# A change to a kernel

A Trainium2 kernel in raw Bass. Each change is traced through the code before it is run; then its result is given, and at the end why.

## The inputs

From the reference program:

~~~python
D_MODEL = 1024
BATCH = 1
SEQ = 256
DEPTH = 2
CHUNK = 64
Q_BLOCK = 128
EPS = 1e-6
HEAD_DIM = 64
FOX_HEADS = 8
FOX_W = FOX_HEADS * HEAD_DIM
SB_HEADS = 8
SB_W = SB_HEADS * HEAD_DIM
MLA_HEADS = 8
MLA_Q_RANK = 384
MLA_KV_RANK = 256
MLA_NOPE = 64
MLA_ROPE = 32
MLA_V = 64
MLA_W = MLA_HEADS * MLA_V
ROPE_BASE = 10000.0
N_BRANCH = 3
D_FF = -(-8 * D_MODEL // (3 * 256)) * 256
SPLIT_WIDTHS = (3 * FOX_W, FOX_HEADS, MLA_Q_RANK, MLA_KV_RANK, MLA_ROPE, 3 * SB_W, N_BRANCH * D_MODEL)
IN_WIDTH = int(sum(SPLIT_WIDTHS))
SPLIT_POINTS = [int(p) for p in np.cumsum(SPLIT_WIDTHS)[:-1]]
GRID_W = 64
CTX_LEN = 256
NEG_INF = -1e30
NA_HEADS = 8
NA_HEAD_DIM = 64
NA_WIDTH = NA_HEADS * NA_HEAD_DIM
NA_KH = 8
NA_KW = 16
SGU_GROUPS = 8
SGU_WIDTH = D_MODEL - NA_WIDTH
SGU_GROUP_DIM = SGU_WIDTH // SGU_GROUPS
SGU_CHUNK = 128
HYB_IN = 3 * NA_WIDTH + 2 * SGU_WIDTH
RET_HEADS = 8
RET_QK_DIM = D_MODEL // RET_HEADS
RET_V_DIM = 2 * RET_QK_DIM
RET_CHUNK = 128
D_FF_2 = 2816
def setup_inputs(seed=0):
    out = dict(first_inputs(seed))
    for name, value in second_inputs(seed + 1).items():
        if name != "x":
            out[name + "_2"] = value
    return out
def setup_inputs(seed=0):
    import zlib
    import numpy as np
    out = dict(_drawn_inputs(seed))
    spreads = {}
    factors = {'b_ada': 3.357,
     'g_mla_q': 8.0,
     'g_mla_kv': 4.997,
     'na_rpb_2': 27.712,
     'ffn_conv_b_2': 5.203,
     'sgu_b_2': 2.843}
    for name, (base, spread) in spreads.items():
        noise = np.random.default_rng([zlib.crc32(name.encode()), seed]).standard_normal(out[name].shape)
        drawn = base * np.exp(spread * noise) if base else spread * noise
        out[name] = __import__('jax').numpy.asarray(drawn.astype(out[name].dtype))
    for name, factor in factors.items():
        out[name] = (out[name] * factor).astype(out[name].dtype)
    return out
~~~

## The kernel

This version passes the check below. Parts that the changes do not touch are left out, as marked.

~~~python
from contextlib import ExitStack
import numpy as np
import concourse.bass as bass
from concourse import mybir
F32 = mybir.dt.float32
F32R = mybir.dt.float32r
BF16 = mybir.dt.bfloat16
I32 = mybir.dt.int32
ACT = mybir.ActivationFunctionType
ALU = mybir.AluOpType
AX = mybir.AxisListType
P = 128
T = 256
D = 1024
KD = D // P
DEPTH = 2
H = 8
DH = 64
W = H * DH
WT = W // P
N_BRANCH = 3
MLA_Q, MLA_KV, ROPE = 384, 256, 32
KQ, KKV = MLA_Q // P, MLA_KV // P
DFF = 2816
FT = DFF // P
EPS = 1e-6
NEG = -1e30
N_ADA = 6 * KD
N_COND = 3
ADA_EARLY = 2 * KD
ADA_SLOTS = 2
LOG_EXP_SET = 6
TILE = P
TILES_PER_PANEL = 8
PANEL = TILES_PER_PANEL * TILE
# ... lines 36 to 41 stand in the diff
PANELS_1 = -(-TILES_1 // TILES_PER_PANEL)
assert PANELS_1 % RING == 0
PAR1 = {}
for _name, _n in (("b_ada", N_ADA), ("g_mix", KD), ("g_ffn", KD), ("g_q", KQ), ("g_kv", KKV), ("b_fox", 1)):
    PAR1[_name] = (sum(n for _, n in PAR1.values()), _n)
N_PAR1 = sum(n for _, n in PAR1.values())
T2 = 2 * T
CONV = 3
GRID, WIN = 64, 16
# ... lines 51 to 58 left out
MISC = {}
for _name, _n in (("g_final", KD), ("gn_g", RVT), ("log_decay", 2 * H)):
    MISC[_name] = (sum(n for _, n in MISC.values()), _n)
N_MISC = sum(n for _, n in MISC.values())
# ... lines 63 to 68 left out
def shape_constants():
# ... lines 70 to 82 left out
    first = np.clip(p % GRID - WIN // 2, 0, GRID - WIN)
# ... lines 84 to 104 left out
def columns(arrays):
    at, out = 0, {}
# ... lines 107 to 122 left out
def tape_block1(i, l):
    w = i["w_in"][l]
    fox, mq, mkv = 3 * W, MLA_Q, MLA_KV
    at = np.cumsum([0, fox, H, mq, mkv, ROPE, 3 * W, 3 * D])
# ... lines 127 to 152 left out
def tape_block2(i, j):
# ... lines 154 to 161 left out
    w, w_out = stationary(i["ffn_w_in_2"][j]), i["ffn_w_out_2"][j]
    for c, (first, last) in enumerate(parts_of(j)):
# ... lines 164 to 182 left out
class Signal:
# ... lines 184 to 190 stand in the diff
    return b if rest == 0 and 0 <= b < N_BRANCH else None
# ... lines 192 to 210 left out
def order_block2():
    def ffn(j):
        o = [f"norm{2 + 2 * j}"]
        for c in range(len(parts_of(j))):
            o += [f"conv{j}_{f}_{n}" for f in made_before(j, c) for n in range(2)]
            o += [f"out{1 + 2 * j}_{c}_{f}" for f in range(KD)]
# ... lines 217 to 230 stand in the diff
    for i in range(H + 3):
# ... lines 232 to 240 left out
def two_blocks(nc, tape, ada_first_in, adas, consts, par1, cond_in, pos_in, x_in, par2_in, misc_in, ctx_in, bias_in,
# ... lines 242 to 245 left out
    ORDER = order_block1()
    GROUP = {name: g for g, name in enumerate(ORDER)}
    ORDER2 = order_block2()
    GROUP2 = {name: g for g, name in enumerate(ORDER2)}
    with ExitStack() as ctx:
        def sb(name, *shape, dt=F32):
            return ctx.enter_context(nc.sbuf_tensor(name, [P, *shape], dt))
        def semaphore(name):
            return ctx.enter_context(nc.semaphore(name))
        def signal(name, per_layer):
            return Signal(semaphore(name), per_layer)
        with nc.sbuf_tensor("ring", [P, RING, PANEL], F32) as ring:
# ... lines 258 to 261 left out
        cst = sb("cst", n_const)
        par1_all = sb("par1_all", DEPTH, N_PAR1)
        par = sb("par", N_PAR1)
        ada_sums = sb("ada_sums", N_ADA, 2)
# ... lines 266 to 270 left out
        par2 = sb("par2", DEPTH, N_PAR2)
        misc = sb("misc", N_MISC)
        gains = sb("gains", 4, 2, KD)
        ada_junk = sb("ada_junk", D, dt=BF16)
        ps = ctx.enter_context(nc.psum_tensor("ps", [P, BANKS, 512], F32))
        WORK = 26232
        with nc.sbuf_tensor("work", [P, WORK + (ADA_SLOTS + N_COND) * D], F32) as work:
# ... lines 278 to 287 left out
        def place(*shape):
            a = -(-taken[0] // ALIGN) * ALIGN
            taken[0] = a + int(np.prod(shape))
            assert taken[0] <= work.shape[1], taken[0]
            return a
        def at(a, *shape):
            return shaped(work[:, a:a + int(np.prod(shape))], shape)
        def at_r(a, *shape):
# ... lines 296 to 298 left out
            with ExitStack() as held:
                if a:
                    held.enter_context(nc.sbuf_tensor(f"before_part{parts[0]}", [P, a], F32))
                t = held.enter_context(nc.sbuf_tensor(f"part{parts[0]}", [P, n], F32R))
            return shaped(t[:, 0:n], shape)
        def carve(*shape):
            return at(place(*shape), *shape)
# ... lines 306 to 315 left out
        def par2_of(j, name, a=0, n=None):
            first, width = PAR2[name]
            return par2[:, j, first + a:first + a + (width if n is None else n)]
        def misc_of(name):
            first, width = MISC[name]
            return misc[:, first:first + width]
        ada_at = WORK
        cond = at(ada_at, N_COND, D)
        ada_slots = at(ada_at + N_COND * D, ADA_SLOTS, D)
        xt = x[:, :, 0:T]
        sq = x[:, :, T:T2]
# ... lines 327 to 350 left out
        rstds = [carve(T), keys[:, 0, 0:T], keys[:, 1, 0:T]]
# ... lines 352 to 357 left out
        ada_first = at(0, ADA_EARLY, D)
# ... lines 359 to 361 left out
        rstd2 = carve(T2)
        ln_sum, ln_var, ln_rstd = carve(4), carve(4), carve(4)
        na_max, na_sum, na_recip = carve(2 * H, 2), carve(2 * H, 2), carve(2 * H, 2)
        U2 = place(2, KD, T2)
# ... lines 366 to 380 stand in the diff
        hidden2 = [carve_pair(HIDDEN_2, T2), pair(BASE2, FT, T)]
        wide_conv = carve(3, 2, T2)
        assert taken[0] <= WIDE_Y
# ... lines 384 to 409 left out
        thin_y = at(DECAY, KD, T)
        late_sq = at(DECAY + 8 * T, KD, T)
        landed = [semaphore(f"panel_landed{s}") for s in range(RING)]
        rounded = semaphore("panel_rounded")
# ... lines 414 to 420 stand in the diff
        prep = signal("prep", 14)
        ada_early = signal("ada_early", ADA_EARLY)
        ADA_LATE = N_ADA - ADA_EARLY
        ada_made = signal("ada_made", ADA_LATE + 2 * ADA_EARLY)
        group_done = signal("group_done", len(ORDER))
        mod_made = signal("mod_made", 5)
        squared = signal("squared", 2 * KD)
        log_mean = signal("log_mean", 4)
        rstd_made = signal("rstd_made", 4)
        scaled = signal("scaled", 2 * KD)
# ... lines 431 to 465 left out
        x_mixed = signal("x_mixed", KD)
        ffn_soft = signal("ffn_soft", 3 * FT)
        ffn_prod = signal("ffn_prod", FT)
# ... lines 469 to 475 stand in the diff
            FREED[f"fox_qk{f}"], FREED[f"sb_qk{f}"] = (qk_made, f), (qk_made, 2 * WT + f)
        for n, branch in enumerate(("fox", "sb", "mla")):
            for b in range(2):
                FREED[f"{branch}_v{b}"] = (v_made, 2 * n + b)
# ... lines 480 to 485 left out
        for s in range(STEPS):
            FREED[f"gate{s}"], FREED[f"pv{s}"] = (gate_soft, 3 * s), (y_made, s)
            FREED[f"score{s}"] = (masked, s) if s < 2 * H else (keep_made, s - 2 * H)
            FREED[f"keys{s}"] = (keys_made, s) if s < 2 * H else (stick_log, s - 2 * H)
# ... lines 490 to 496 stand in the diff
            return ps[:, GROUP[name] % BANKS]
        def done(name, l):
            return group_done(GROUP[name], l)
        NORMS, POSTS = 5, 4
# ... lines 501 to 506 left out
        scaled2 = signal("scaled2", NORMS * KD)
# ... lines 508 to 513 left out
        y2_scaled = signal("y2_scaled", POSTS * KD)
# ... lines 515 to 530 left out
        gelu_made = signal("gelu_made", 4)
# ... lines 532 to 609 left out
        def halves_of(m):
            return ((slice(0, T), 0), (slice(T, T2), 1)) if m < 4 else ((slice(0, T), 0),)
        wide_sq, wide_y = at(WIDE_SQ, KD, T2), at(WIDE_Y, KD, T2)
        SQ_OF = [at(WIDE_SQ, KD, T), at(SGU, KD, T2), wide_sq, wide_sq, late_sq]
        Y_OF = [wide_y, wide_y, thin_y, thin_y]
# ... lines 615 to 626 left out
        READ, READ2 = {}, {}
        block = ctx.enter_context(nc.Block())
        @block.sync
        def _(sp):
# ... lines 631 to 641 left out
        def _(pool):
# ... lines 643 to 648 left out
        def _(pe):
            tile_at = [0]
            base = [0]
            def take(n):
                panel, first = divmod(tile_at[0], TILES_PER_PANEL)
# ... lines 654 to 658 left out
                cols = slice(first * TILE, (first + n) * TILE)
# ... lines 660 to 671 left out
            def stream(dsts, blocks):
                n = len(blocks[0])
                last = []
# ... lines 675 to 688 left out
            with pe.Fori(0, DEPTH) as l:
                base[0] = l * PANELS_1
                uk = pairs(u_r, u_l, KD)
                def open_bank(name):
                    g = GROUP[name]
                    if g >= BANKS:
                        freed, n = FREED[ORDER[g - BANKS]]
                        pe.wait_ge(*freed(n, l))
                    return bank(name)
                def stat(name, parts):
                    dst = open_bank(name)[:, 0:T]
                    for k, (sig, n, part) in enumerate(parts):
# ... lines 701 to 708 left out
                def values(branch, src_r, src_l, n_k):
                    names = [f"{branch}_v{b}" for b in range(2)]
                    blocks = [pairs(src_r, src_l, n_k, slice(b * P, (b + 1) * P)) for b in range(2)]
                    for mm in stream([open_bank(n) for n in names], blocks):
                        mm.then_inc(group_done.sem, 1)
                    READ[names[-1]] = tile_at[0] // TILES_PER_PANEL
                pe.wait_ge(loaded["cst"], 16)
# ... lines 716 to 782 left out
                def weighted_values(s):
# ... lines 784 to 792 left out
                    cols = slice(h * DH, (h + 1) * DH)
# ... lines 794 to 819 left out
            def open2(name):
                g = GROUP2[name]
                if g >= BANKS:
                    freed, n = FREED2[ORDER2[g - BANKS]]
# ... lines 824 to 891 left out
            def na_by_keys(n):
                for q in range(2):
                    pe.wait_ge(*na_probs_made(2 * n + q))
                    if q == 0 or n < H:
                        dst = open2(f"na_keys{na_part(n, q)}")
                    for k in range(4 if n < H else 2):
                        c = k * P if n < H else k * T + q * P
                        mm = pe.transpose(dst[:, c:c + P], na_probs[:, n % 3, q, k * P:(k + 1) * P], const("ident"))
                    if q == 1 or n < H:
                        mm.then_inc(group2_done.sem, 1)
            def na_values(n):
                h, r = n % H, slice(64 * (n % 2), 64 * (n % 2) + 64)
                dst = open2(f"na_pv{n}")[r, 0:T]
                pe.wait_ge(*na_keys_made(na_part(n, 1 if n < H else 0)))
                if n == 0:
                    pe.wait_ge(*na_v_made(3))
                ks = range(4) if n < H else range(2)
                for k in ks:
# ... lines 910 to 922 stand in the diff
                project2(f"out0_0_{f}", pairs(branches_r, branches_l, KD))
            stat2("post0", y2_squared, 0, YSQ_OF[0], T2)
            feed_forward2(0)
            assert tile_at[0] == TILES_2[0]
# ... lines 927 to 978 left out
        def _(act):
# ... lines 980 to 988 left out
            def sigmoid(dst, src, sig, n, *l):
                act.activation(dst, src, ACT.Exp, scale=-1.0).then_inc(sig.sem, 1)
                act.wait_ge(*sig(3 * n, *l))
                act.activation(dst, dst, ACT.Ln, bias=1.0).then_inc(sig.sem, 1)
# ... lines 993 to 1000 stand in the diff
            act.dma_start(par2[:, :, :], par2_in).then_inc(loaded["par2"], 16)
            act.dma_start(misc[:, :], misc_in).then_inc(loaded["misc"], 16)
            act.wait_ge(loaded["cond"], 16)
            sigmoid(cond_e, cond, prep_act, 0)
            act.wait_ge(*prep(9))
# ... lines 1006 to 1010 left out
            with act.Fori(0, DEPTH) as l:
                layer = l
                base[0] = l * PANELS_1
                def finished(name):
# ... lines 1015 to 1023 stand in the diff
                        act.activation(u_r[:, k, :], sq[:, k, :], ACT.Identity, bias=mod[:, shift * KD + k, 0:1])\
# ... lines 1025 to 1037 left out
                def load_ada(t):
                    if t >= ADA_SLOTS:
# ... lines 1040 to 1047 stand in the diff
                act.activation(fox_l[0:H, :], bank("fox_f")[0:H, 0:T], ACT.Abs, bias=par_of("b_fox")[0:H, :])\
                    .then_inc(fox_soft.sem, 1)
# ... lines 1050 to 1056 left out
                for f in range(KQ + KKV):
                    act.wait_ge(*done(f"lat{f}", l))
                    act.activation(latent[:, f, :], bank(f"lat{f}")[:, 0:T], ACT.Copy).then_inc(lat_made.sem, 1)
                    act.activation(sq[:, f, :], bank(f"lat{f}")[:, 0:T], ACT.Square).then_inc(lat_sq.sem, 1)
# ... lines 1061 to 1168 left out
                act.activation(dst, dst, ACT.Exp, scale=-0.5).then_inc(rstd2_made.sem, 1)
            def load_ada2(t):
# ... lines 1171 to 1176 stand in the diff
                    act.wait_ge(*ready(k))
                    act.activation(SQ_OF[m][:, k, 0:n], x[:, k, 0:n], ACT.Square).then_inc(squared2.sem, 1)
                inverse_rms2(f"norm{m}", rstd2[:, 0:n])
                if chunk is None:
                    return
                for k in range(KD):
                    act.wait_ge(*scaled2(m * KD + k))
                    for cols, c in halves_of(m):
                        a = act.activation(u2_r[:, k, cols], SQ_OF[m][:, k, cols], ACT.Identity,
                                           bias=mod[:, chunk * KD + k, c:c + 1])
                    a.then_inc(u2_round.sem, 1)
            def outputs(m, c, n_parts):
                for f in range(KD):
# ... lines 1190 to 1192 left out
                    src = bank2(name)[:, 0:n]
                    if c == 0:
                        act.activation(Y_OF[m][:, f, :], src, ACT.Copy).then_inc(y2_copied.sem, 1)
                    if c == n_parts - 1:
                        if c > 0:
                            act.wait_ge(*y2_added((c - 1) * KD + f))
                            src = Y_OF[m][:, f, :]
# ... lines 1200 to 1203 left out
            def feed_forward2(j, beside):
# ... lines 1205 to 1207 left out
                def mids(f):
                    for half in range(2):
                        at = half * FT + f
# ... lines 1211 to 1224 left out
                def round_hidden(f):
                    g = j * FT + f
                    act.wait_ge(*conv_whole(g))
                    if f >= slots:
                        part = [c for c, (a, b) in enumerate(parts_of(j)) if a <= f - slots < b][0]
                        act.wait_ge(*done2(f"out{1 + 2 * j}_{part}_{KD - 1}"))
                    act.activation(h_r[:, f % slots, :], raw[:, f % 2, :], ACT.Copy).then_inc(hidden2_round.sem, 1)
                for c, (first, last) in enumerate(parts_of(j)):
# ... lines 1233 to 1237 left out
                            round_hidden(f - 1)
# ... lines 1239 to 1252 stand in the diff
                act.wait_ge(*done2(f"na_qk{f}"))
# ... lines 1254 to 1259 stand in the diff
                    act.wait_ge(*gelu_made(c - 2))
                act.activation(t, part, ACT.Square).then_inc(gelu_sq.sem, 1)
# ... lines 1262 to 1267 left out
            for half, name in enumerate(("sgu_g", "sgu_u")):
                for f in range(4):
                    act.wait_ge(*done2(f"{name}{f}"))
                    act.activation(sgu_in[:, WT + f if half == 0 else f, :], bank2(f"{name}{f}"), ACT.Copy)\
# ... lines 1272 to 1277 stand in the diff
                    for b in range(4):
                        act.wait_ge(*ln_steps(2 + b))
                        act.activation(sgu_t[:, b // 2, (b % 2) * W:(b % 2 + 1) * W], sgu_in[:, WT + b, :], ACT.Square,
                                       accum_out=ln_var[:, b:b + 1]).then_inc(ln_sq.sem, 1)
                    act.wait_ge(*ln_sq(3))
# ... lines 1283 to 1289 stand in the diff
            for t in range(WT):
                act.wait_ge(*mix_whole(t))
                act.activation(branches_r[:, WT + t, :], mix_t[:, t % 2, :], ACT.Copy).then_inc(mix2_round.sem, 1)
            def na_softmax(n):
                p = na_probs[:, n % 3]
                for q in range(2):
                    if q == 0 or n < H:
# ... lines 1297 to 1300 left out
                        src = bank2(f"na_score{part}")
                        if n < H:
                            act.activation(p[:, q, T:T2], src[:, T:T2], ACT.Copy).then_inc(na_copied.sem, 1)
# ... lines 1304 to 1306 left out
                for q in range(2):
                    act.wait_ge(*na_max_made(na_part(n, q if n < H else 0)))
                    cols = slice(0, T2 if n < H else T)
# ... lines 1310 to 1321 stand in the diff
                        act.wait_ge(*done2(name))
                        if n < H:
                            act.activation(na_keys[:, n % 2, :, q * P:(q + 1) * P],
                                           bank2(name).rearrange("p (k q) -> p k q", k=4), ACT.Copy).then_inc(na_keys_made.sem, 1)
# ... lines 1326 to 1333 stand in the diff
                                   bank2(f"na_pv{n}")[r, 0:T], ACT.Copy).then_inc(na_y_round.sem, 1)
            for t in range(ADA_LATE, ADA_LATE + 4):
                load_ada2(t)
# ... lines 1337 to 1343 left out
            act.dma_start(ret_mask, mask_in).then_inc(loaded["mask"], 16)
            norm_in(3, lambda k: x2_made(KD + k), 0)
            act.wait_ge(*u2_made(3 * KD - 1))
            act.dma_start(ret_dist, dist_in).then_inc(loaded["dist"], 16)
# ... lines 1348 to 1352 left out
            for c in range(4):
                for b in range(4):
                    act.wait_ge(*done2(f"ret_v{c}_{b}"))
# ... lines 1356 to 1415 left out
        def _(dve):
# ... lines 1417 to 1428 left out
            pos, ang, kk = rope_0[:, 0, :], rope_0[:, 1, :], rope_c[:, :]
            dve.wait_ge(loaded["pos"], 16)
            dve.wait_ge(loaded["cst"], 16)
            dve.tensor_copy(rope_s[:, :], pos.bitcast(I32)).then_inc(prep.sem, 1)
            dve.wait_ge(*prep(0))
            dve.tensor_scalar(ang, rope_s[:, :], const("inv_freq"), None, ALU.mult).then_inc(prep.sem, 1)
            dve.wait_ge(*prep(1))
            dve.tensor_scalar(kk, ang, 1.0 / turn, whole, ALU.mult, ALU.add).then_inc(prep.sem, 1)
            dve.wait_ge(*prep(2))
            dve.tensor_scalar(kk, kk, whole, None, ALU.subtract).then_inc(prep.sem, 1)
            for n, part in enumerate((part1, part2, part3)):
                dve.wait_ge(*prep(3 + n))
                dve.scalar_tensor_tensor(ang, kk, -part, ang, ALU.mult, ALU.add).then_inc(prep.sem, 1)
            dve.wait_ge(*prep(6))
# ... lines 1443 to 1462 stand in the diff
                before = const("before").unsqueeze(1).to_broadcast([P, 2, P])
                def diagonals(t):
                    return t.rearrange("p (a b) -> p a b", b=P)[:, 0:3:2, :]
                def ada(t):
# ... lines 1467 to 1474 left out
                def modulation(first, last, n):
                    dve.tensor_tensor(mod[:, first:last, 0], ada_sums[:, first:last, 0], par_of("b_ada")[:, first:last], ALU.add)\
                        .then_inc(mod_made.sem, 1)
                    dve.wait_ge(*mod_made(n, l))
                def gain(dst, g, chunk, n):
                    dve.scalar_tensor_tensor(dst[:, :], mod[:, chunk * KD:(chunk + 1) * KD, 0], 1.0, par_of(g),
# ... lines 1481 to 1490 stand in the diff
                def values(n, branch, dst):
                    for b in range(2):
                        dve.wait_ge(*done(f"{branch}_v{b}", l))
                        dve.tensor_copy(dst[:, b, :], bank(f"{branch}_v{b}")).then_inc(v_made.sem, 1)
                def rotate(n, straight, swapped, dst):
# ... lines 1496 to 1502 left out
                    dve.tensor_tensor(dst, rope_t[:, 0, :], rope_t[:, 1, :], ALU.add).then_inc(rope_made.sem, 1)
                dve.tensor_copy(par[:, :], par1_all[:, bass.ds(l, 1), :].rearrange("p a n -> p (a n)"))\
                    .then_inc(mod_made.sem, 1)
                dve.wait_ge(*mod_made(0, l))
# ... lines 1507 to 1535 left out
                def logits(s):
                    b, h = divmod(s, H)
                    src = bank(f"score{s}")[:, 0:3 * P]
# ... lines 1539 to 1618 left out
                for f in range(KD):
                    dve.wait_ge(*done(f"w_out{f}", l))
                    dve.scalar_tensor_tensor(xt[:, f, :], bank(f"w_out{f}")[:, 0:T], mod[:, 2 * KD + f, 0:1], xt[:, f, :],
                                             ALU.mult, ALU.add).then_inc(x_mixed.sem, 1)
                dve.wait_ge(*rstd_made(3, l))
                dve.wait_ge(*x_mixed(KD - 1, l))
# ... lines 1625 to 1628 left out
                for f in range(FT):
# ... lines 1630 to 1639 left out
                    if f < ADA_EARLY:
                        ada(ADA_LATE + f)
                hidden_rest(FT - 1)
# ... lines 1643 to 1649 stand in the diff
                for c in range(n_cond):
                    n = ada2_last(t) - (n_cond - 1 - c)
# ... lines 1652 to 1657 stand in the diff
                    .then_inc(mod2_made.sem, 1)
                dve.wait_ge(*mod2_made(10 * j + n))
            def gain2(j, n, last):
                chunk = (1, 2, 4, 5)[n]
                for c in range(2):
                    m, g = mod[:, chunk * KD:(chunk + 1) * KD, c], par2_of(j, "norm_g", n * KD, KD)
                    if n % 2 == 0:
                        a = dve.scalar_tensor_tensor(gains[:, n, c, :], m, 1.0, g, ALU.add, ALU.mult)
                    else:
                        a = dve.tensor_tensor(gains[:, n, c, :], m, g, ALU.mult)
                    a.then_inc(mod2_made.sem, 1)
# ... lines 1669 to 1686 stand in the diff
                                                     u2_r[:, k, cols].bitcast(F32), ALU.add, ALU.subtract)
                    a.then_inc(u2_made.sem, 1)
# ... lines 1689 to 1700 stand in the diff
                n, conv, raw = (T2, wide_conv, wide_h) if j == 0 else (T, thin_conv, thin_h)
# ... lines 1702 to 1704 left out
                def taps(f):
                    for half in range(2):
                        g = 2 * (j * FT + f) + half
                        at = half * FT + f
                        src = bank2(f"conv{j}_{f}_{half}")[:, 0:n].rearrange("p (s t) -> p s t", s=spans)
                        dst = conv[:, half, f % 2, :].rearrange("p (s t) -> p s t", s=spans)
                        dve.wait_ge(*conv_mid(g))
                        dve.scalar_tensor_tensor(dst[:, :, 1:T], src[:, :, 0:T - 1], par2_of(j, "conv_w", at, 1),
                                                 dst[:, :, 1:T], ALU.mult, ALU.add).then_inc(conv_left.sem, 1)
                        dve.wait_ge(*conv_left(g))
                        dve.scalar_tensor_tensor(dst[:, :, 0:T - 1], src[:, :, 1:T], par2_of(j, "conv_w", 4 * FT + at, 1),
                                                 dst[:, :, 0:T - 1], ALU.mult, ALU.add).then_inc(conv_made.sem, 1)
# ... lines 1717 to 1733 left out
                for c, (first, last) in enumerate(parts_of(j)):
# ... lines 1735 to 1744 left out
                    if c > 0:
                        for f in range(KD):
                            name, y = f"out{1 + 2 * j}_{c}_{f}", Y_OF[1 + 2 * j][:, f, :]
                            dve.wait_ge(*done2(name))
                            dve.wait_ge(*(y2_copied(KD + f) if c == 1 else y2_added((c - 2) * KD + f)))
# ... lines 1750 to 1756 stand in the diff
            norm_in(1, 0, 0)
            dve.wait_ge(loaded["na"], 16 * 3)
# ... lines 1759 to 1762 left out
            def gelu(c):
                part, t = gelu_part(c), sgu_t[:, c % 2, :]
                dve.wait_ge(*gelu_sq(c))
                dve.tensor_scalar(t, t, 0.044715, 1.0, ALU.mult, ALU.add).then_inc(gelu_poly.sem, 1)
                dve.wait_ge(*gelu_poly(c))
# ... lines 1768 to 1774 stand in the diff
            dve.tensor_reduce(ln_sum, gating, AX.X, ALU.add).then_inc(ln_steps.sem, 1)
            dve.wait_ge(*ln_steps(0))
            dve.tensor_scalar(ln_sum, ln_sum, 1.0 / W, None, ALU.mult).then_inc(ln_steps.sem, 1)
# ... lines 1778 to 1781 left out
            dve.wait_ge(*ln_root(1))
# ... lines 1783 to 1790 stand in the diff
                s = mix_t[:, t % 2, :]
                if t >= 2:
                    dve.wait_ge(*mix2_made(t - 2))
                dve.tensor_tensor(s.rearrange("p (b q) -> p b q", b=4), bank2(f"mix{t}").rearrange("p (b q) -> p b q", b=4),
                                  sgu_b[:, t, :].unsqueeze(1).to_broadcast([P, 4, P]), ALU.add).then_inc(mix_biased.sem, 1)
# ... lines 1796 to 1819 left out
            def na_normalise(n):
                p = na_probs[:, n % 3]
                cols = slice(0, T2 if n < H else T)
                dve.wait_ge(*na_exp(2 * n + 1))
                dve.reciprocal(na_recip[:, n, :], na_sum[:, n, :]).then_inc(na_recips.sem, 1)
                dve.wait_ge(*na_recips(n))
# ... lines 1826 to 1839 stand in the diff
                    rest(branches_l[r, h // 2, cols], bank2(f"na_pv{n}")[r, 0:T], branches_r[r, h // 2, cols])\
                        .then_inc(na_y_made.sem, 1)
            dve.wait_ge(*ada2_made(ada2_last(ADA_LATE - 1)))
            modulation2(0, ADA_EARLY, N_ADA, 3)
# ... lines 1844 to 1855 left out
            dve.wait_ge(*y2_scaled(2 * KD - 1))
            dve.wait_ge(*ada2_made(ada2_last(ADA_LATE + N_ADA - 1)))
# ... lines 1858 to 1931 left out
def kernel(**inputs):
# ... lines 1933 to 1937 left out
    par1 = np.zeros((P, DEPTH, N_PAR1), np.float32)
# ... lines 1939 to 1944 left out
    par2 = np.zeros((P, DEPTH, N_PAR2), np.float32)
# ... lines 1946 to 1950 left out
    misc = np.concatenate([feature_major(i["g_final"]), feature_major(i["ret_gn_g_2"][0]),
# ... lines 1952 to 1981 left out
~~~

## The check

Each version is built for the chip and then run in the instruction-level simulator with its race detector on. The run must end, and the outputs must be finite and agree with the reference within bounds. A version can fail by a data race, a semaphore race, a deadlock, NaN or inf, wrong values, a read of memory that it has not written, or a refusal by the build. The simulator fills memory that was never written with NaN and refuses most reads of bytes that still belong to an earlier tile.

## Change 1, to the kernel above

~~~diff
--- before.py
+++ after.py
@@ -36,6 +36,7 @@
 RING = 7
 BANKS = 8
 SIGMAS = 11
+LAG = 2
 STEPS = N_BRANCH * H
 TILES_1 = (KD + 3 * 4 * KD + KQ * KD + KKV * KD + 2 * KD + 3 * 4 * KD + (4 + 2 + 2) * KQ + 8 * KKV
            + 3 * KD * KD + 3 * KD * WT + KD * KD + 2 * FT * KD + KD * FT)
@@ -184,7 +185,7 @@
     def __init__(self, sem, per_layer):
         self.sem, self.per_layer = sem, per_layer
     def __call__(self, n, layer=0):
-        assert 0 <= n < self.per_layer
+        assert 0 <= n < 2 * self.per_layer
         return self.sem, layer * self.per_layer + n + 1
 def branch_at(i):
     b, rest = divmod(i - H - 2, H)
@@ -217,14 +218,14 @@
         return o + [f"post{1 + 2 * j}"]
     o = ["norm0", "norm1"] + [f"na_qk{f}" for f in range(2 * WT)] + [f"sgu_g{b}" for b in range(4)]
     o += [f"sgu_u{f}" for f in range(WT)] + [f"na_v{b}" for b in range(4)] + [f"mix{t}" for t in range(WT)]
-    for i in range(2 * H + 2):
+    for i in range(2 * H + 3):
         if i < 2 * H:
             o += [f"na_score{2 * i + q}" for q in range(2)] if i < H else [f"na_score{H + i}"]
-        n = i - 1
+        n = i - 2
         if 0 <= n < 2 * H:
             o += [f"na_keys{2 * n + q}" for q in range(2)] if n < H else [f"na_keys{H + n}"]
-        if i >= 2:
-            o.append(f"na_pv{i - 2}")
+        if i >= 3:
+            o.append(f"na_pv{i - 3}")
     o += [f"out0_0_{f}" for f in range(KD)] + ["post0"] + ffn(0)
     o += ["norm3"] + [f"ret_qk{f}" for f in range(2 * H)] + [f"ret_v{c}_{b}" for c in range(4) for b in range(4)]
     o += [f"ret_g{f}" for f in range(RVT)]
@@ -366,15 +367,17 @@
         u2_r, u2_l = pair(U2, KD, T2)
         branches_r, branches_l = u2_r, u2_l
         BASE2 = taken[0]
-        na_qk, na_v = carve(2 * WT, T2), carve(4, W)
+        na_qk = carve(2 * WT, T2)
+        NA_V = place(4, W)
+        na_v = at(NA_V, 4, W)
         sgu_w, sgu_b = carve(H, P), carve(WT, P)
         na_bias = carve(2, H, T)
         SGU = place(2 * WT, T2)
         sgu_in = at(SGU, 2 * WT, T2)
-        sgu_t = ada_slots.rearrange("p a n -> p (a n)").rearrange("p (a n) -> p a n", a=2)
+        sgu_t = at(NA_V, 2, 2 * W)
         assert SGU + 10 * T2 <= WORK
         na_probs, na_keys = at(SGU, 3, 2, T2), at(SGU + 6 * T2, 2, 4, T)
-        mix_t = sgu_t[:, :, 0:T2]
+        mix_t = carve(2, T2)
         WIDE_SQ, WIDE_Y = BASE2, BASE2 + 12 * D
         assert WIDE_Y + KD * T2 <= WORK and BASE2 + 9 * D < SGU
         taken[0] = BASE2
@@ -414,7 +417,7 @@
         parted = semaphore("panel_parted")
         panel_used = semaphore("panel_used")
         ada_landed = [semaphore(f"ada_landed{s}") for s in range(ADA_SLOTS)]
-        loaded = {n: semaphore(f"loaded_{n}") for n in ("cst", "par1", "cond", "ada", "pos", "x", "par2", "misc", "ctx", "na",
+        loaded = {n: semaphore(f"loaded_{n}") for n in ("cst", "par1", "cond", "ada0", "ada1", "ada2", "ada3", "pos", "x", "par2", "misc", "ctx", "na",
                                                         "axial", "dist", "mask")}
         stored = semaphore("stored")
         prep_act = signal("prep_act", 5)
@@ -469,7 +472,7 @@
         ffn_whole = signal("ffn_whole", FT)
         hidden_round = signal("hidden_round", FT)
         hidden_made = signal("hidden_made", FT)
-        x_done = signal("x_done", KD)
+        x_ready = signal("x_ready", KD)
         FREED = {"stat_mix": (log_mean, 0), "fox_f": (fox_low, 0), "k_rope": (rope_mul, 0), "k_swap": (rope_mul, 1),
                  "stat_q": (log_mean, 1), "stat_kv": (log_mean, 2), "stat_ffn": (log_mean, 3)}
         for f in range(2 * WT):
@@ -490,7 +493,7 @@
         for f in range(KD):
             for b in range(3):
                 FREED[f"branch{b}_{f}"] = (gated_made, b * KD + f)
-            FREED[f"w_out{f}"], FREED[f"down{f}"] = (x_mixed, f), (x_done, f)
+            FREED[f"w_out{f}"], FREED[f"down{f}"] = (x_mixed, f), (x_ready, KD + f)
         for f in range(FT):
             FREED[f"ffn_gate{f}"], FREED[f"ffn_up{f}"] = (ffn_prod, f), (ffn_whole, f)
         def bank(name):
@@ -910,13 +913,13 @@
                     mm = pe.matmul(dst, lhsT=na_v[:, k if n < H else 2 + k, h * DH:(h + 1) * DH], rhs=na_keys[:, n % 2, k, :],
                                    start=(k == 0), stop=(k == ks[-1]))
                 mm.then_inc(group2_done.sem, 1)
-            for i in range(2 * H + 2):
+            for i in range(2 * H + 3):
                 if i < 2 * H:
                     na_scores(i)
-                if 0 <= i - 1 < 2 * H:
-                    na_by_keys(i - 1)
-                if i >= 2:
-                    na_values(i - 2)
+                if 0 <= i - 2 < 2 * H:
+                    na_by_keys(i - 2)
+                if i >= 3:
+                    na_values(i - 3)
             pe.wait_ge(*na_y_made(2 * H - 1))
             pe.wait_ge(*mix2_made(WT - 1))
             for f in range(KD):
@@ -993,8 +996,10 @@
                 act.wait_ge(*sig(3 * n + 1, *l))
                 act.activation(dst, dst, ACT.Exp, scale=-1.0).then_inc(sig.sem, 1)
             act.dma_start(cond.rearrange("p a n -> p (a n)"), cond_in.partition_broadcast(P)).then_inc(loaded["cond"], 16)
-            act.dma_start(ada_first, ada_first_in).then_inc(loaded["ada"], 16)
             act.dma_start(xt, x_in).then_inc(loaded["x"], 16)
+            for q in range(4):
+                some = slice(q * ADA_EARLY // 4, (q + 1) * ADA_EARLY // 4)
+                act.dma_start(ada_first[:, some, :], ada_first_in[:, some, :]).then_inc(loaded[f"ada{q}"], 16)
             act.dma_start(cst[:, :], consts).then_inc(loaded["cst"], 16)
             act.dma_start(par1_all[:, :, :], par1).then_inc(loaded["par1"], 16)
             act.dma_start(rope_0[:, 0, :].bitcast(I32), pos_in.partition_broadcast(P)).then_inc(loaded["pos"], 16)
@@ -1015,9 +1020,6 @@
                     act.wait_ge(*done(name, l))
                     if name in READ:
                         round_panels(READ[name] + RING)
-                def squares(src):
-                    for k in range(KD):
-                        act.activation(sq[:, k, :], src[:, k, :], ACT.Square).then_inc(squared.sem, 1)
                 def shifted(n, shift):
                     for k in range(KD):
                         act.wait_ge(*scaled(n * KD + k, l))
@@ -1040,8 +1042,9 @@
                         act.wait_ge(*ada_made(ada_last(t - ADA_SLOTS), l))
                     act.dma_start(ada_slot(t), adas[bass.ds(l * N_ADA + t, 1), :, :].rearrange("a p n -> p (a n)"))\
                         .then_inc(ada_landed[t % ADA_SLOTS], 16)
-                act.wait_ge(*mod_made(2, l))
-                squares(xt)
+                for k in range(KD):
+                    act.wait_ge(*x_ready(k, l))
+                    act.activation(sq[:, k, :], xt[:, k, :], ACT.Square).then_inc(squared.sem, 1)
                 inverse_rms(0, "stat_mix", D)
                 shifted(0, 0)
                 act.wait_ge(*done("fox_f", l))
@@ -1171,6 +1174,9 @@
                 if t >= ADA_SLOTS:
                     act.wait_ge(*ada2_made(ada2_last(t - ADA_SLOTS)))
                 act.dma_start(ada_slot(t), adas[DEPTH * N_ADA + t]).then_inc(ada_landed[t % ADA_SLOTS], 16)
+            def load_ada2_pair(n):
+                load_ada2(2 * n)
+                load_ada2(2 * n + 1)
             def norm_in(m, ready, chunk):
                 n = T if m in (0, 4) else T2
                 for k in range(KD):
@@ -1239,14 +1245,14 @@
                     if last == FT:
                         round_hidden(FT - 1)
                     outputs(1 + 2 * j, c, len(parts_of(j)))
-            act.wait_ge(*x_done(KD - 1, DEPTH - 1))
+            act.wait_ge(*x_ready(KD - 1, DEPTH))
             act.dma_start(x[:, :, T:T2], ctx_in).then_inc(loaded["ctx"], 16)
             act.dma_start(na_bias, bias_in).then_inc(loaded["na"], 16)
             act.dma_start(sgu_w, sgu_w_in).then_inc(loaded["na"], 16)
             act.dma_start(sgu_b, sgu_b_in).then_inc(loaded["na"], 16)
             act.dma_start(rope_c[:, :], axial[:, 0, :]).then_inc(loaded["axial"], 16)
             act.dma_start(rope_s[:, :], axial[:, 1, :]).then_inc(loaded["axial"], 16)
-            norm_in(0, lambda k: x_done(k, DEPTH - 1), None)
+            norm_in(0, lambda k: x_ready(k, DEPTH), None)
             act.wait_ge(loaded["ctx"], 16)
             norm_in(1, lambda k: scaled2(k), 0)
             for f in range(2 * WT):
@@ -1254,6 +1260,7 @@
                 act.activation(na_qk[:, f, :], bank2(f"na_qk{f}"), ACT.Copy, scale=DH ** -0.5 if f < WT else 1.0)\
                     .then_inc(na_qk_made.sem, 1)
                 finished2(f"na_qk{f}")
+                load_ada2_pair(f)
             def gelu(c):
                 part, t = gelu_part(c), sgu_t[:, c % 2, :]
                 if c >= 2:
@@ -1272,6 +1279,7 @@
                         .then_inc(sgu_copied.sem, 1)
                     finished2(f"{name}{f}")
                     if f % 2 == 1:
+                        load_ada2_pair(2 * WT + 2 * half + f // 2)
                         act.wait_ge(*sgu_copied(4 * half + f))
                         gelu(2 * half + f // 2)
                 if half == 0:
@@ -1283,7 +1291,9 @@
                     act.activation(ln_rstd, ln_var, ACT.Ln, scale=1.0 / W, bias=const("eps")).then_inc(ln_root.sem, 1)
                     act.wait_ge(*ln_root(0))
                     act.activation(ln_rstd, ln_rstd, ACT.Exp, scale=-0.5).then_inc(ln_root.sem, 1)
+            act.wait_ge(*gelu_made(3))
             for b in range(4):
+                load_ada2_pair(2 * WT + 4 + b)
                 act.wait_ge(*done2(f"na_v{b}"))
                 act.activation(na_v[:, b, :], bank2(f"na_v{b}"), ACT.Copy).then_inc(na_v_made.sem, 1)
                 finished2(f"na_v{b}")
@@ -1310,12 +1320,10 @@
                     act.activation(p[:, q, cols], p[:, q, cols], ACT.Exp, bias=na_max[:, n, q:q + 1],
                                    accum_out=na_sum[:, n, q:q + 1]).then_inc(na_exp.sem, 1)
             act.wait_ge(*mix2_made(WT - 1))
-            for i in range(2 * H + 2):
+            for i in range(2 * H + 3):
                 if i < 2 * H:
-                    load_ada2(2 * i)
-                    load_ada2(2 * i + 1)
                     na_softmax(i)
-                n = i - 1
+                n = i - 2
                 if 0 <= n < 2 * H:
                     for q in range(2 if n < H else 1):
                         name = f"na_keys{na_part(n, q)}"
@@ -1326,8 +1334,8 @@
                         else:
                             act.activation(na_keys[:, n % 2, 0:2, :], bank2(name).rearrange("p (k q) -> p k q", k=2), ACT.Copy)\
                                 .then_inc(na_keys_made.sem, 1)
-                if i >= 2:
-                    n = i - 2
+                if i >= 3:
+                    n = i - 3
                     h, r = n % H, slice(64 * (n % 2), 64 * (n % 2) + 64)
                     act.wait_ge(*done2(f"na_pv{n}"))
                     act.activation(branches_r[r, h // 2, 0:T] if n < H else branches_r[r, h // 2, T:T2],
@@ -1443,20 +1451,22 @@
             dve.tensor_scalar(pos, ang, 3.1415925, -3.1415925, ALU.min, ALU.max).then_inc(prep.sem, 1)
             dve.wait_ge(*prep(7))
             dve.tensor_scalar(ang, pos, 0.5, None, ALU.mult).then_inc(prep.sem, 1)
-            dve.memset(ada_sums[:, :, :], 0.0).then_inc(prep.sem, 1)
+            dve.memset(ada_sums[:, :, 0:1], 0.0).then_inc(prep.sem, 1)
+            dve.wait_ge(*prep(9))
+            dve.wait_ge(loaded["x"], 16)
+            dve.memset(ada_sums[:, :, 1:2], 0.0).then_inc(x_ready.sem, KD)
             dve.wait_ge(*prep_act(2))
             dve.tensor_tensor(cond, cond, cond_e, ALU.mult).then_inc(prep.sem, 1)
             dve.wait_ge(*prep(10))
             for t in range(ADA_EARLY):
                 ada_product(ada_first[:, t, :], ada_sums[:, t, 0:1], cond[:, 0, :], ada_early,
-                            ada_early(t - 1) if t else None, (loaded["ada"], 16))
+                            ada_early(t - 1) if t else None, (loaded[f"ada{t * 4 // ADA_EARLY}"], 16))
             dve.wait_ge(*prep_act(4))
             dve.tensor_tensor(rope_c[:, :], rope_c[:, :], rope_c[:, :], ALU.mult).then_inc(prep.sem, 1)
             dve.wait_ge(*prep(11))
             dve.tensor_scalar(rope_c[:, :], rope_c[:, :], -2.0, 1.0, ALU.mult, ALU.add).then_inc(prep.sem, 1)
             dve.tensor_scalar(rope_s[:, :], rope_s[:, :], const("rope_sign"), None, ALU.mult).then_inc(prep.sem, 1)
             dve.wait_ge(loaded["par1"], 16)
-            dve.wait_ge(loaded["x"], 16)
             dve.wait_ge(*prep(13))
             dve.wait_ge(*ada_early(ADA_EARLY - 1))
             with dve.Fori(0, DEPTH) as l:
@@ -1481,10 +1491,13 @@
                                              ALU.add, ALU.mult).then_inc(mod_made.sem, 1)
                     dve.wait_ge(*mod_made(n, l))
                 def normalised(n, gain, shift):
-                    for k in range(KD):
-                        dve.scalar_tensor_tensor(sq[:, k, :], xt[:, k, :], gain[:, k:k + 1], rstds[0],
-                                                 ALU.mult, ALU.mult).then_inc(scaled.sem, 1)
-                    for k in range(KD):
+                    for i in range(KD + LAG):
+                        if i < KD:
+                            dve.scalar_tensor_tensor(sq[:, i, :], xt[:, i, :], gain[:, i:i + 1], rstds[0],
+                                                     ALU.mult, ALU.mult).then_inc(scaled.sem, 1)
+                        k = i - LAG
+                        if k < 0:
+                            continue
                         dve.wait_ge(*u_round(n * KD + k, l))
                         dve.scalar_tensor_tensor(u_l[:, k, :], sq[:, k, :], mod[:, shift * KD + k, 0:1],
                                                  u_r[:, k, :].bitcast(F32), ALU.add, ALU.subtract).then_inc(u_made.sem, 1)
@@ -1643,7 +1656,7 @@
                 for f in range(KD):
                     dve.wait_ge(*done(f"down{f}", l))
                     dve.scalar_tensor_tensor(xt[:, f, :], bank(f"down{f}")[:, 0:T], mod[:, 5 * KD + f, 0:1], xt[:, f, :],
-                                             ALU.mult, ALU.add).then_inc(x_done.sem, 1)
+                                             ALU.mult, ALU.add).then_inc(x_ready.sem, 1)
             def ada2(t):
                 landed_t = (ada_landed[t % ADA_SLOTS], DEPTH * (N_ADA // ADA_SLOTS * 16) + 16 * (t // ADA_SLOTS + 1))
                 n_cond = ada2_conds(t)
@@ -1652,6 +1665,9 @@
                     to = (ADA_EARLY + t) % N_ADA
                     ada_product(ada_slot(t), ada_sums[:, to, c:c + 1], cond[:, 1 + c, :], ada2_made,
                                 ada2_made(n - 1) if n else ada_made(ADA_LATE + 2 * ADA_EARLY - 1, DEPTH - 1), landed_t)
+            def ada2_pairs(first, last):
+                for t in range(2 * first, 2 * last):
+                    ada2(t)
             def modulation2(j, first, last, n):
                 dve.tensor_tensor(mod[:, first:last, :], ada_sums[:, first:last, :],
                                   par2_of(j, "b_ada", first, last - first).unsqueeze(2).to_broadcast([P, last - first, 2]), ALU.add)\
@@ -1669,18 +1685,20 @@
                 dve.wait_ge(*mod2_made(10 * j + last))
             def norm_in(m, kind, chunk):
                 dve.wait_ge(*rstd2_made(ROOT[f"norm{m}"]))
-                for k in range(KD):
-                    if m == 0:
+                if m == 0:
+                    for k in range(KD):
                         dve.scalar_tensor_tensor(xt[:, k, :], xt[:, k, :], misc_of("g_final")[:, k:k + 1], rstd2[:, 0:T],
                                                  ALU.mult, ALU.mult).then_inc(scaled2.sem, 1)
+                    return
+                for n in range(KD + LAG):
+                    if n < KD:
+                        for cols, c in halves_of(m):
+                            a = dve.scalar_tensor_tensor(SQ_OF[m][:, n, cols], x[:, n, cols], gains[:, kind, c, n:n + 1],
+                                                         rstd2[:, cols], ALU.mult, ALU.mult)
+                        a.then_inc(scaled2.sem, 1)
+                    k = n - LAG
+                    if k < 0:
                         continue
-                    for cols, c in halves_of(m):
-                        a = dve.scalar_tensor_tensor(SQ_OF[m][:, k, cols], x[:, k, cols], gains[:, kind, c, k:k + 1],
-                                                     rstd2[:, cols], ALU.mult, ALU.mult)
-                    a.then_inc(scaled2.sem, 1)
-                if m == 0:
-                    return
-                for k in range(KD):
                     dve.wait_ge(*u2_round((m - 1) * KD + k))
                     for cols, c in halves_of(m):
                         a = dve.scalar_tensor_tensor(u2_l[:, k, cols], SQ_OF[m][:, k, cols], mod[:, chunk * KD + k, c:c + 1],
@@ -1689,12 +1707,15 @@
             def norm_out(m, kind):
                 n = T2 if m < 2 else T
                 dve.wait_ge(*rstd2_made(ROOT[f"post{m}"]))
-                for k in range(KD):
-                    for cols, c in halves_of(1 if m < 2 else 4):
-                        a = dve.scalar_tensor_tensor(Y_OF[m][:, k, cols], Y_OF[m][:, k, cols], gains[:, kind, c, k:k + 1],
-                                                     rstd2[:, cols], ALU.mult, ALU.mult)
-                    a.then_inc(y2_scaled.sem, 1)
-                for k in range(KD):
+                for i in range(KD + 1):
+                    if i < KD:
+                        for cols, c in halves_of(1 if m < 2 else 4):
+                            a = dve.scalar_tensor_tensor(Y_OF[m][:, i, cols], Y_OF[m][:, i, cols], gains[:, kind, c, i:i + 1],
+                                                         rstd2[:, cols], ALU.mult, ALU.mult)
+                        a.then_inc(y2_scaled.sem, 1)
+                    k = i - 1
+                    if k < 0:
+                        continue
                     dve.wait_ge(*y2_scaled(m * KD + k))
                     dve.tensor_tensor(x[:, k, 0:n], x[:, k, 0:n], Y_OF[m][:, k, :], ALU.add).then_inc(x2_made.sem, 1)
             def feed_forward2(j, beside):
@@ -1750,7 +1771,7 @@
                             dve.tensor_tensor(y, y, bank2(name)[:, 0:n], ALU.add).then_inc(y2_added.sem, 1)
             dve.wait_ge(loaded["misc"], 16)
             dve.wait_ge(loaded["par2"], 16)
-            dve.wait_ge(*x_done(KD - 1, DEPTH - 1))
+            dve.wait_ge(*x_ready(KD - 1, DEPTH))
             modulation2(0, 0, ADA_EARLY, 0)
             gain2(0, 0, 2)
             norm_in(0, None, None)
@@ -1768,7 +1789,9 @@
                 dve.tensor_tensor(t, t, part, ALU.mult).then_inc(gelu_in.sem, 1)
                 dve.wait_ge(*gelu_soft(3 * c + 2))
                 dve.tensor_tensor(part, part, t, ALU.mult).then_inc(gelu_made.sem, 1)
+            ada2_pairs(0, 2 * WT)
             gelu(0)
+            ada2_pairs(2 * WT, 2 * WT + 1)
             gelu(1)
             dve.wait_ge(*gelu_made(1))
             gating = sgu_in[:, WT:2 * WT, :]
@@ -1783,8 +1806,11 @@
             for b in range(4):
                 dve.tensor_scalar(gating[:, b, :], gating[:, b, :], ln_rstd[:, b:b + 1], None, ALU.mult)\
                     .then_inc(ln_made.sem, 1)
+            ada2_pairs(2 * WT + 1, 2 * WT + 2)
             gelu(2)
+            ada2_pairs(2 * WT + 2, 2 * WT + 3)
             gelu(3)
+            ada2_pairs(2 * WT + 3, ADA_LATE // 2)
             for t in range(WT):
                 dve.wait_ge(*done2(f"mix{t}"))
                 dve.wait_ge(*gelu_made(3))
@@ -1826,14 +1852,12 @@
                 for q in range(2):
                     dve.tensor_scalar(p[:, q, cols], p[:, q, cols], na_recip[:, n, q:q + 1], None, ALU.mult)\
                         .then_inc(na_probs_made.sem, 1)
-            for i in range(2 * H + 2):
+            for i in range(2 * H + 3):
                 if i < 2 * H:
                     na_softmax(i)
                     na_normalise(i)
-                    ada2(2 * i)
-                    ada2(2 * i + 1)
-                if i >= 2:
-                    n = i - 2
+                if i >= 3:
+                    n = i - 3
                     h, r = n % H, slice(64 * (n % 2), 64 * (n % 2) + 64)
                     cols = slice(0, T) if n < H else slice(T, T2)
                     dve.wait_ge(*na_y_round(n))
~~~

### Trace

1. Hunks in order.
- `LAG = 2` is added, and the `Signal` assert is relaxed to `2 * self.per_layer`.
- `order_block2` moves na_keys to trip n+2 and na_pv to n+3.
- Work layout: `sgu_t` moves onto NA_V, and `mix_t` gets its own carve.
- Semaphores: four `ada0..3`; `x_done` becomes `x_ready`; `FREED["down{f}"]` becomes `(x_ready, KD + f)`.
- PE: the attention loop has 19 trips.
- ACT: x is loaded before a quartered ada_first; `squares` is removed; the stat_mix squares wait on `x_ready(k, l)` instead of `mod_made(2, l)`; `load_ada2_pair` calls move earlier; a `gelu_made(3)` wait is added.
- DVE: the ada_sums memset is split, the second half incrementing `x_ready` by KD; `normalised`, `norm_in` and `norm_out` interleave; ada2 pairs move into the gelu phase; the attention loop changes.

2. Do the x_ready counts agree? The memset gives 8. Layer 0 waits for k+1, so 1..8. The layer 0 down updates give 9..16, and `x_ready(k, 1)` is 8+k+1. After layer 1 the count is 24, equal to `x_ready(KD-1, DEPTH)`. The bank release `x_ready(KD+f, l)` is 8l+8+f+1, the right update, and KD+f = 15 passes the assert. The Trainium skill's overview gives compute increments as 1; it does not say that 8 is refused. This stays a small risk.

3. Prep counts: the first memset is the tenth increment, so `prep(9)` is met, and cond is index 10. Column 1 of ada_sums is ordered before later writers through x_ready, the squares, stat_mix and `rstd_made`. The x load is waited for before x_ready rises. Quarters: t=0 uses ada0, t=7 ada1, t=15 ada3, each on its own semaphore with a full 16.

4. Is work memory safe with the early squares? ACT's first writes go to `sq`, inside x. `inverse_rms(0, ...)` then writes `rstds[0]`, a carve in work, while DVE may still read `ada_first = at(0, ADA_EARLY, D)`, work columns 0..16383. The old `mod_made(2, l)` wait ordered the two, since DVE waits `ada_early(15)` before its loop. The offset of `rstds[0]` stands in omitted lines, so this remains open.

5. The same removed wait covered PSUM. In `open_bank`, `if g >= BANKS` alone waits, so groups 0..7 of layer 1 wait for no bank release. The question is which bank stat_mix meets. As the first statistic it is taken as group 0, bank 0.

6. Group count from the tile formula and FREED: fox_f 1, fox and sb qk 16, v 6, lat 5, k_rope and k_swap 2, MLA query 8 and key 4, gates 24, branches 24, w_out 8, ffn 44, down 8. That is 150. Four statistics give 154. Scores, keys and pv at 24 each give 226. Part of order_block1 is omitted, so an unseen group could alter this.

7. With 226 groups and down last, down0..7 are groups 218..225, in banks 2,3,4,5,6,7,0,1. Bank 0 holds down6. PE issues all the downs, then stat_mix of layer 1, whose first matmul needs its first square. ACT now makes that square after `x_ready(0, 1)` = 9, which proves only that DVE consumed down0. DVE's read `bank("down6")[:, 0:T]` is proved by 15. Nothing printed orders the k=0 matmul into bank 0 columns 0:T after that read; PE's order covers only PE's writes. Before the change, `mod_made(2, l)` came from DVE after all eight reads. A length divisible by 8, or a hidden PE wait, would close this.

8. Block 2 restarts at bank 0 too, but ACT first waits `x_ready(KD - 1, DEPTH)`, count 24. That transition is covered, unlike the one between layers.

9. Layout: sgu_t is 2×1024 = 2048 columns, exactly na_v's 4×512. ACT writes na_v only after `act.wait_ge(*gelu_made(3))`, and the ln squares were closed by `ln_sq(3)`. mix_t takes SGU+8·T2 to SGU+10·T2, within the assert. It shares bytes with `na_keys[:, 1]`, but ACT waits `mix2_made(WT - 1)` before attention.

10. Ada pairs: ACT loads pairs 0..7 with na_qk, 8 and 9 with sgu_g, 10 and 11 with sgu_u, 12..15 with na_v: 32 tiles. DVE takes 0..7, gelu 0, 8, gelu 1, ln, 9, gelu 2, 10, gelu 3, 11..15. At pair 9 ACT waits for pair 8, which DVE does after gelu 0, already served by ACT. Pair 12 waits for 11, after gelu 3, also served. No cycle is visible. Four omitted DVE lines precede `gelu`; a wait there for later na_qk copies would change that. Slots 0 and 1 are free through x_ready 24, as DVE's block 1 products precede the downs.

11. Attention trips. At i=3, probs slot 0 is rewritten; PE transposed n=0 in trip 2 before scores(3), and a score wait by ACT implies it (DVE's softmax lines are omitted). At i=10, keys(8) overwrites slot 0 after ACT waited for pv(6) at i=9. Last, i=18 handles pv15. Bank waits at i=5: score takes the bank of keys(1), keys(3) those of pv(0) and score(4), all served by earlier trips. No deadlock is seen.

12. Interleaves: u_round(k) follows ACT's read of scaled k, so the own-engine read is covered. In `norm_out`, x2_made(0) now comes while later Y rows are still being scaled. The next squares go to wide_sq, BASE2..+4096, against wide_y at BASE2+12288; late_sq starts 2048 past thin_y. These are disjoint.

13. Weighing: the strongest finding is step 7, PE's stat_mix of layer 1 against DVE's read of a later down bank; step 4 is a second possible race from the same removed wait. Counts and deadlock checks came out clean. The forecast is a data race on PSUM at the layer boundary, held back by the omitted group order.

Verdict before the run: it fails with a data race (chance of passing: 40 in 100).

### Result

The version failed with a data race.

~~~text
PsumBankConflict: PSUM bank conflict (core 0): PE WRITE(ps) and the earlier DVE READ(ps) both use PSUM bank 0, partitions 0-31, and nothing orders them: the earlier instruction is DVE instruction #448 and engine PE is only synchronized with DVE instructions through #442.
Prior Instruction I-18169 : DVE TensorScalarPtr wait:S[group_done]>=R[DVE_tmp_18166] out=[dt.float32@x_set+3072:[[4096, 128], [1, 256]]] in=[dt.float32@ps_set:[[4096, 128], [1, 256]], dt.float32@mod_set+92:[[96, 128], [1, 1]], dt.float32@x_set+3072:[[4096, 128], [1, 256]]] op0=AluOpType.mult reverse0=False op1=AluOpType.add reverse1=False apply_transpose=False is_tensor_scalar_addr=False is_scalar_tensor_tensor=True is_tensor_tensor_scan=False negate_second_output=False  update:S[x_ready]++1
Current Instruction I-189 :  PE Matmult wait:S[squared]>=R[PE_tmp_186] out=[dt.float32@ps_set:[[4096, 128], [1, 256]]] in=[dt.float32@x_set+256:[[4096, 128], [1, 256]], dt.float32@cst_set+128:[[1347, 128], [1, 128]]] start_tensor_calc=True stop_tensor_calc=False tile_size=(128, 128) tile_position=(0, 0) 
~~~

## Trying a fix

Step 7 found this fault: DVE #448 updates `x_set+3072`, row 6, so it reads `down6` in bank 0; PE's I-189 is the `stat_mix` matmul, ordered only through #442, row 0. PE must itself wait for all eight updates, leaving the early squares alone.

~~~diff
--- before.py
+++ after.py
@@ -716,4 +716,5 @@
                         mm.then_inc(group_done.sem, 1)
                     READ[names[-1]] = tile_at[0] // TILES_PER_PANEL
+                pe.wait_ge(*x_ready(KD - 1, l))
                 pe.wait_ge(loaded["cst"], 16)
                 stat("stat_mix", [(squared, k, sq[:, k, :]) for k in range(KD)])
~~~

PE waits for 8 in layer 0, supplied by the memset, and 16 in layer 1, after all eight `down` reads. This covers groups 0 to 7 in every bank. PE has already issued those downs, so no cycle appears. Later increments are ordered after the counted ones by DVE. Layer 0 ran without a report, which makes step 4 unlikely; block 2 may still hide a fault. Chance of passing: 80 in 100.

The patched version passed the check.

The run confirms, in the simulator alone and on no chip, that a PE wait for the `down` updates ends the conflict. It cures the fault and keeps the early squares. "PE must itself wait for all eight updates" is too strong: `down6` needs only `x_ready(6, 1)`, count 15, and ACT could have waited instead. What is given up is overlap: the first seven `stat_mix` matmuls wait for the eighth update too.

## Why change 1 failed

Before the change, `act.wait_ge(*mod_made(2, l))` protected the bank: DVE raises it only after the previous layer's `down` updates, so ACT's first square, and PE behind it, came later. The deciding rule is the message's, and the Trainium skill's PSUM page agrees: two engines on one bank and quadrant at once raise `PSUM_COLLISION` on the chip, with wrong data possible.

The trace in hindsight. The forecast was right, and step 7 decided it.

The group total of 226 in step 6 and `stat_mix` as group 0 in step 5 rested partly on left-out lines; the message confirms bank 0 for both accesses.

The passing run settles for the simulator that the increment by KD is accepted and that the attention and ada reordering neither deadlocks nor races. The second suspicion, step 4's `rstds[0]` against `ada_first`, stands in code the repair leaves alone: in layer 0 the new wait asks for 8, which the memset supplies before the `ada_first` products. The patched version keeps that order and no race was reported, so the doubt closes there.

To carry over. When a wait for a whole phase is replaced by per-item waits, list every resource the old wait also protected. In a loop whose first groups skip the bank-release wait, check each first bank against its last reader in the previous trip.
